# A change to a kernel

A Trainium2 kernel in raw Bass. Each change is traced through the code before it is run; then its result is given, and at the end why.

## The inputs

From the reference program:

~~~python
D_MODEL = 1024
BATCH = 1
SEQ = 256
DEPTH = 2
N_A_LAYERS = DEPTH // 2
N_B_LAYERS = DEPTH - N_A_LAYERS
POOL_WINDOWS = (2, 4, 8, 16)
N_POOL_GROUPS = len(POOL_WINDOWS)
POOL_GROUP = D_MODEL // N_POOL_GROUPS
HEAD_DIM = 64
N_HEADS = D_MODEL // HEAD_DIM
MOBA_BLOCK = 256
MOBA_TOPK = 3
Q_BLOCK = 128
NUM_BUCKETS = 32
MAX_DISTANCE = 128
D_FF = -(-8 * D_MODEL // (3 * 256)) * 256
EPS = 1e-6
N_MIXERS = 4
N_HEADS_GROUP = D_MODEL // (N_MIXERS * HEAD_DIM)
GROUP_WIDTH = N_HEADS_GROUP * HEAD_DIM
MIX_WIDTH = N_MIXERS * GROUP_WIDTH
Q_BLK = 128
GRID_W = 64
NA_ROWS = 8
NA_COLS = 16
DIFF_QK_DIM = HEAD_DIM // 2
DIL_PATTERNS = ((128, 1), (512, 4), (2048, 16))
MLA_Q_RANK = D_MODEL // 4
MLA_KV_RANK = D_MODEL // 8
MLA_NOPE = HEAD_DIM
MLA_ROPE = HEAD_DIM // 2
MLA_V = HEAD_DIM
ROPE_THETA = 10000.0
T5_BUCKETS = 32
T5_MAX_DIST = 1024
T5_HEADS = 2 * N_HEADS_GROUP
D_FF_2 = ((8 * D_MODEL + 3 * 256 - 1) // (3 * 256)) * 256
_drawn_inputs = setup_inputs
def setup_inputs(seed=0):
    out = dict(first_inputs(seed))
    for name, value in second_inputs(seed + 1).items():
        if name != "x":
            out[name + "_2"] = value
    return out
def setup_inputs(seed=0):
    import zlib
    import numpy as np
    out = dict(_drawn_inputs(seed))
    spreads = {}
    factors = {'kv_norm': 2.668, 'na_rpb_2': 4.45, 'mla_q_norm_2': 8.0, 'mla_kv_norm_2': 6.864}
    for name, (base, spread) in spreads.items():
        noise = np.random.default_rng([zlib.crc32(name.encode()), seed]).standard_normal(out[name].shape)
        drawn = base * np.exp(spread * noise) if base else spread * noise
        out[name] = __import__('jax').numpy.asarray(drawn.astype(out[name].dtype))
    for name, factor in factors.items():
        out[name] = (out[name] * factor).astype(out[name].dtype)
    return out
~~~

## The kernel

This version passes the check below. Parts that the changes do not touch are left out, as marked.

~~~python
import math
from contextlib import ExitStack
import numpy as np
import concourse.bass as bass
from concourse import mybir
F32 = mybir.dt.float32
F32R = mybir.dt.float32r
ALU = mybir.AluOpType
ACT = mybir.ActivationFunctionType
AX_X = mybir.AxisListType.X
P = 128
T = 256
D = 1024
TT = T // P
KC = D // P
HALF = 512
DFF = 2816
FB = 256
# ... lines 19 to 26 left out
HD = 64
# ... lines 28 to 30 left out
MLA_D = HD + ROPE
# ... lines 32 to 53 left out
def shape_constants():
# ... lines 55 to 82 left out
    first = np.clip(c - 8, 0, 48)[:, None]
    inside = (c[None, :] >= first) & (c[None, :] < first + 16)
# ... lines 85 to 92 left out
def moba_script():
    def unit(n):
        return [("unit", n), ("split", n + 2), ("proj", n)]
    s = [("kv_h",), ("pair", 0), ("split", 2), ("q_norm",), ("proj", 1), ("split", 3), ("q_h",)]
    for n in range(2, 6):
        s += [("unit", n)] + ([("split", n + 2)] if n > 2 else [("split", 4)]) + [("proj", n)]
# ... lines 99 to 104 left out
    s += S(0, 1) + unit(6) + TH(0, 1) + S(2, 3) + unit(7) + TH(2, 3) + V(0)
    s += S(4, 5) + unit(8) + TH(4, 5) + S(6, 7) + [("tile", 9, 0), ("split", 11)] + TH(6, 7) + V(1)
    s += S(8, 9) + [("tile", 9, 1), ("proj", 10)] + TH(8, 9) + S(10, 11) + [("unit", 11), ("split", 12), ("proj", 11)] + TH(10, 11) + V(2)
    s += S(12, 13) + [("unit", 12), ("split", 13), ("split", 14)] + TH(12, 13) + S(14, 15) + unit(13) + TH(14, 15) + V(3)
    s += unit(14) + [("unit", 15)]
    return s
def mix_script():
    s = []
    def unit(n):
        return [("unit", n), ("split", n + 2), ("proj", n)]
    def S(*x):
        return [("S", i) for i in x]
    def N(*x):
        return [("N", i) for i in x]
    def TH(*x):
# ... lines 120 to 126 stand in the diff
    s += TH(4, 5) + S(8, 9) + TH(6, 7) + V(4, 5) + S(10, 11) + N(8, 9, 10, 11) + unit(8)
    s += TH(8, 9) + S(12, 13) + V(6, 7) + [("O", 1)] + V(8, 9) + S(14, 15) + N(12, 13) + [("O_lo", 1)] + N(14, 15) + unit(9)
    s += TH(10, 11) + [("scores", 16), ("scores", 17)] + V(10, 11) + [("diff_stats",), ("exps", 16), ("exps", 17)] + N(16, 17) + [("diff_norm",)] + unit(10)
    s += [("diff_T",)] + S(18, 19) + N(18, 19) + TH(12) + unit(11)
    s += TH(13, 14) + V(12, 13) + TH(15) + unit(12)
    s += V(14, 15) + [("O", 3), ("O_lo", 3)] + unit(13) + [("unit", 14)]
    return s
def bass_two_stacks(nc, a, c, out):
    ctx = ExitStack()
    with ctx:
        def sb(name, shape, dt=F32):
            return ctx.enter_context(nc.sbuf_tensor(name, shape, dt))
        def sem(name):
            return ctx.enter_context(nc.semaphore(name))
# ... lines 141 to 148 left out
        o_hi = sb("o_hi", [P, KC + 2, T], F32R)
        o_lo = sb("o_lo", [P, KC + 2, T], F32R)
        qall = sb("qall", [P, KC, T])
        qg = sb("qg", [P, 2, 2, T])
        kg = sb("kg", [P, 2, 2, T])
        vg = sb("vg", [P, 2, TT, 4 * HD])
        bias = sb("bias", [P, 5120])
        pr = sb("pr", [P, 8, 2, T])
# ... lines 157 to 184 left out
        wukv = sb("wukv", [P, 4, 2, HD])
        band_flat = qall[:, :, :].rearrange("p k t -> p (k t)")
        band = band_flat[:, 0:4 * BAND_W]
        band_s = [band_flat[:, (1 + i) * 4 * BAND_W:(2 + i) * 4 * BAND_W] for i in range(TT)]
        gain_rows = xn[0:KC, 0, 0:P]
        onehots = bias[0:T5_ROW + NBUCKET + 1, 0:SEQ_D]
        vecs = bias[:, SEQ_D:2 * SEQ_D]
        pool_y = pr[:, 0:4, :, :].rearrange("p i a b -> p i (a b)")
        rpb_pad = pr[:, 6, 0, 0:P]
# ... lines 194 to 199 stand in the diff
        up32 = pr[:, 5, :, :]
        def latq(t):
            return xn[:, 0, t * MLA_QR:(t + 1) * MLA_QR]
        kv_sq = xn[:, 0, 512:768]
        latT = xn[:, 1, 0:768].rearrange("p (c t) -> p c t", c=3)
# ... lines 205 to 211 left out
        banks = ctx.enter_context(nc.psum_tensor("bank", [P, 8, HALF], F32))
        bank = [banks[:, i, :] for i in range(8)]
# ... lines 214 to 216 left out
        raw_in = [sem(f"raw_in{i}") for i in range(SLOTS)]
        hi_ready, lo_ready, units_used = sem("hi_ready"), sem("lo_ready"), sem("units_used")
        x_in = [sem("x_in0"), sem("x_in1")]
        small_in, scale_in, ident_in = sem("small_in"), sem("scale_in"), sem("ident_in")
        pool_w_in, pool_hi, pool_lo, pool_out = sem("pool_w_in"), sem("pool_hi"), sem("pool_lo"), sem("pool_out")
        gain_turned, gcol_ready, last_square = sem("gain_turned"), sem("gcol_ready"), sem("last_square")
        table_in, onehot_in = sem("table_in"), sem("onehot_in")
        layer_in = [sem("layer_in0"), sem("layer_in1")]
        gains_in = [sem("gains_in0"), sem("gains_in1")]
# ... lines 226 to 232 stand in the diff
        acc_ready = sem("acc_ready")
        scaled_ready = sem("scaled_ready")
        gate_sum, up_sum = sem("gate_sum"), sem("up_sum")
        silu_ready, glu_ready, act_hi, act_ready = sem("silu_ready"), sem("glu_ready"), sem("act_hi"), sem("act_ready")
        act_tile0 = sem("act_tile0")
        gate_up_tile0, act_transposed = sem("gate_up_tile0"), sem("act_transposed")
        proj_out, pair_tile0 = sem("proj_out"), sem("pair_tile0")
        scores, maxed, exped, summed, normed = sem("scores"), sem("maxed"), sem("exped"), sem("summed"), sem("normed")
        transposed, pt_ready, pv_done = sem("transposed"), sem("pt_ready"), sem("pv_done")
        out_hi, out_lo = sem("out_hi"), sem("out_lo")
        mla_sq, mla_ms, mla_rs, mla_lat, mla_t, mla_tT = (sem("mla_sq"), sem("mla_ms"), sem("mla_rs"),
                                                          sem("mla_lat"), sem("mla_t"), sem("mla_tT"))
        kv_sum, kv_mean, kv_rsqrt, kv_bcast, kv_lat = sem("kv_sum"), sem("kv_mean"), sem("kv_rsqrt"), sem("kv_bcast"), sem("kv_lat")
        mla_g, mla_rope, mla_qk, mla_copied = sem("mla_g"), sem("mla_rope"), sem("mla_qk"), sem("mla_copied")
        d_sq, d_red, d_ms, d_rs, d_n = sem("d_sq"), sem("d_red"), sem("d_ms"), sem("d_rs"), sem("d_n")
        lam_r, lam_x, lam_done, vchain = sem("lam_r"), sem("lam_x"), sem("lam_done"), sem("vchain")
        pool_d, rpb_in, ones_set, zeros_set = sem("pool_d"), sem("rpb_in"), sem("ones_set"), sem("zeros_set")
        fin, stored = sem("fin"), sem("stored")
# ... lines 251 to 273 left out
        for l in range(2):
            i0, q0, _ = stage_items(l)
            nt = 0
            for ev in mix_script():
                if ev[0] == "T":
                    first = item_of_head(ev[1])
                    for i in range(first, first + (2 if 8 <= ev[1] < 12 else 1)):
                        freed[i0 + i] = q0 + nt + 1
# ... lines 282 to 288 left out
        def mix_bank(n):
            return (6 if n in (2, 3) else 4) + n % 2
# ... lines 291 to 332 left out
        def _(sp):
            def load(src, n, b=0, slot=None):
# ... lines 335 to 337 left out
                dst = raw[:, s, :]
                if tuple(src.shape)[1:] == (KC, 160):
                    dst = raw[:, s, 0:KC * 160]
                dst = dst.rearrange("p (k n) -> p k n", k=src.shape[1])
                sp.dma_start(dst, src).then_inc(raw_in[s], 16)
# ... lines 343 to 377 left out
            for part, landed in enumerate((pool_w_in, raw_in[0])):
                sp.dma_start(pool_w[:, 4 * part:4 * part + 4, :],
                             a["pool_w"][:, 2 * part:2 * part + 2].rearrange("a g (k p) n -> p (a g k) n", p=P)).then_inc(landed, 16)
# ... lines 381 to 431 left out
            for l in range(2):
                for n in range(15):
# ... lines 434 to 436 left out
                    if 1 <= n < 5:
                        if n == 1:
                            sp.wait_ge(*((exped, 16 + 8) if l else (normed, 16)))
                        load_na(l, n - 1)
                    if n == 5 and l == 0:
                        for i, dst in ((0, bias_diff), (1, bias_dil)):
                            sp.dma_start(dst, bass.AP(vec_dram, (16 + 4 * i) * SEQ_D, [[1, P], [SEQ_D, 4], [1, 384]])).then_inc(bias2_in, 16)
# ... lines 444 to 462 left out
        def _(pool):
# ... lines 464 to 477 left out
                pool.tensor_tensor(rstd[:, t:t + 1], msq[:, t:t + 1], neghalf[:, 0:1], ALU.pow).then_inc(rstd_ready, 1)
            def mask_na(l):
                pool.wait_ge(na_in, 256 * (l + 1))
                if l == 0:
                    pool.wait_ge(small_in, 14 * 16)
                for q in range(2):
# ... lines 484 to 505 stand in the diff
                rsqrt(v)
            for t in range(TT):
                pool.wait_ge(msq_ready, tile_no(5, t) + 1)
                pool.tensor_tensor(rstd[:, t:t + 7:6], msq[:, t:t + 7:6], neghalf[:, 0:2], ALU.pow).then_inc(rstd_ready, 2)
            mix(0)
# ... lines 511 to 516 left out
        def _(act):
            def split(n, b=0):
# ... lines 519 to 522 left out
                if n in (MIX_U[0] + 1, MIX_U[1] + 1):
                    for dst, src in kr_parts(whi[:, s, :], raw[:, s, :]):
                        i = act.activation(dst, src, ACT.Copy)
# ... lines 526 to 538 left out
            def h_out(j, t, h):
                dst = o_hi if j == 3 else h_hi
                act.wait_ge(xT_ready, 4 * (HT_NO[j] - 1) + 2 * t + h + 1)
                act.activation(dst[:, 4 * h:4 * h + 4, t * P:(t + 1) * P],
# ... lines 543 to 557 left out
            def ffn(f):
# ... lines 559 to 578 left out
                def first_act_hi():
                    act.wait_ge(act_transposed, f + 1)
                    act.activation(o_hi[:, 0:2, :], bank[ACC[2]][:, :].rearrange("p (c k) -> p c k", c=2), ACT.Copy).then_inc(act_hi, 1)
# ... lines 582 to 607 left out
            def proj_copy(no, n, dst, bk, scale=1.0):
                act.wait_ge(units_used, n + 1)
                act.activation(dst, bk, ACT.Copy, scale=scale).then_inc(proj_out, 1)
            def exps(i, item, biased, width0=T):
                act.wait_ge(maxed, i + 1)
# ... lines 613 to 618 left out
                e.then_inc(exped, 1)
# ... lines 620 to 632 left out
            def pool_whi(part):
                act.wait_ge((pool_w_in, raw_in[0])[part], 16)
                cols = slice(part * UNIT // 2, (part + 1) * UNIT // 2)
                act.activation(whi[:, 0, cols], raw[:, 0, cols], ACT.Copy).then_inc((pool_hi, hi_ready)[part], 1)
# ... lines 637 to 646 left out
            for ev in moba_script():
# ... lines 648 to 654 left out
                elif k == "proj" and ev[1] < 12:
                    n = ev[1]
                    bk = bank[6 if n == 2 else 4 + n % 2]
                    if n in MOBA_V:
# ... lines 659 to 665 left out
                        i.then_inc(proj_out, 2)
# ... lines 667 to 669 left out
                    else:
                        g = MOBA_K.index(n)
                        if g >= 2:
                            act.wait_ge(scores, 4 * g - 4)
# ... lines 674 to 682 left out
            def mix(l):
                i0, q0, p0 = stage_items(l)
                hd0 = 16 + 16 * l
                u0 = MIX_U[l]
                if l == 0:
                    done = [16]
                    def next_square(src, t, h, acc):
                        act.wait_ge(squares, done[0])
                        act.activation(junk[:, :], src[:, t, h * HALF:(h + 1) * HALF], ACT.Square, scale=1.0 / 32,
                                       accum_out=acc[:, t, h:h + 1]).then_inc(squares, 1)
                        done[0] += 1
# ... lines 694 to 716 left out
                for ev in mix_script():
# ... lines 718 to 720 left out
                    elif k == "proj":
                        n = ev[1]
                        bk = bank[mix_bank(n)]
# ... lines 724 to 731 left out
                        elif n == 1:
                            act.wait_ge(units_used, u0 + 2)
                            act.activation(kv_sq, bk[:, 0:T], ACT.Square, scale=MLA_KVR ** -0.5).then_inc(mla_sq, 1)
                        elif n < 11:
                            g, kind = MIX_PROJ[n]
                            par = (g + 1) % 2
# ... lines 738 to 743 stand in the diff
                            if kind < 2 and g == 2:
                                act.wait_ge(scores, i0 + 8)
                            if kind == 2 and g:
                                act.wait_ge(pv_done, hd0 + 4 * g)
                            proj_copy(n, u0 + n, dst, bk[:, :], scale)
                    elif k == "mla_T":
# ... lines 750 to 754 left out
                    elif k == "mla_G":
                        act.wait_ge(mla_g, 3 * l + 1)
                        for c2 in range(2):
                            act.activation(qall[0:HD, 2 * c2:2 * c2 + 2, :], bank[c2][0:HD, :].rearrange("p (c k) -> p c k", c=2),
                                           ACT.Copy, scale=MLA_D ** -0.5)
                        act.wait_ge(mla_g, 3 * l + 2)
                        for c2 in range(2):
                            act.activation(qall[0:HD, 4 + 2 * c2:6 + 2 * c2, :], bank[2 + c2][0:HD, :].rearrange("p (c k) -> p c k", c=2), ACT.Copy)
                        act.wait_ge(mla_g, 3 * l + 3)
                        act.activation(vg[:, 0].rearrange("p a b -> p (a b)"), bank[6][:, :], ACT.Copy).then_inc(mla_copied, 1)
                    elif k in ("S", "exps"):
                        exps(i0 + ev[1], ev[1], ev[1] >= 4)
# ... lines 767 to 769 left out
                    elif k == "diff_stats":
                        act.wait_ge(pv_done, hd0 + 12)
                        act.activation(dsquare, bank[6][:, :], ACT.Square, scale=HD ** -0.5).then_inc(d_sq, 1)
                    elif k == "diff_T":
                        act.wait_ge(transposed, q0 + nt + 1)
                        act.wait_ge(lam_done, 2)
                        act.activation(o_hi[:, 2:4, :], bank[2 + (q0 + nt) % 2][:, :].rearrange("p (c k) -> p c k", c=2),
# ... lines 777 to 789 left out
        def _(dve):
# ... lines 791 to 795 left out
            def split(n, b=0):
                s = slot_of(n)
                dve.wait_ge(hi_ready, n + 1 + 3 * b)
                if n in (MIX_U[0] + 1, MIX_U[1] + 1):
                    parts = zip(kr_parts(wlo[:, s, :], raw[:, s, :]), kr_parts(whi[:, s, :], raw[:, s, :]))
# ... lines 801 to 803 left out
                else:
                    dve.tensor_tensor(wlo[:, s, :], raw[:, s, :], whi[:, s, :].bitcast(F32), ALU.subtract).then_inc(lo_ready, 1)
# ... lines 806 to 818 left out
            def normalise(j, t, h):
# ... lines 820 to 825 left out
                dst = x if j == 5 else xn
                done = x_ready if j == 5 else fin if j == 10 else xn_ready
                dve.scalar_tensor_tensor(out=dst[:, t, cols], in0=x[:, t, cols], scalar=rstd[:, t:t + 1],
                                         in1=gains[:, j % 2, cols], op0=ALU.mult, op1=ALU.mult).then_inc(done, 1)
            def h_lo_out(j, t, h):
                dst, hi = (o_lo, o_hi) if j == 3 else (h_lo, h_hi)
                dve.wait_ge(hT_hi, 4 * HT_NO[j] + 2 * t + h + 1)
                cols = (slice(None), slice(4 * h, 4 * h + 4), slice(t * P, (t + 1) * P))
                dve.tensor_tensor(dst[cols], bank[2 * t + h][:, :].rearrange("p (c k) -> p c k", c=4),
                                  hi[cols].bitcast(F32), ALU.subtract).then_inc(hT_lo, 1)
# ... lines 836 to 879 left out
            def lambdas():
# ... lines 881 to 886 left out
                for l in range(2):
# ... lines 888 to 890 left out
                    dve.tensor_scalar(subln_s[:, l:l + 1], subln[:, l:l + 1], 1.0 - init, None, ALU.mult).then_inc(lam_done, 1)
                dve.wait_ge(lam_done, 2)
            def ffn(f):
                u0, e0, g0 = FFN_U[f], NB * f, (NB - 1) * f
                j = [1, 4, 7, 9][f]
                def pool_scale(t, h):
# ... lines 897 to 903 left out
                    dve.tensor_tensor(pool_y[:, no, :], bank[ACC[no]][:, :],
                                      pt[:, h, :], ALU.mult).then_inc(pool_out, 1)
# ... lines 906 to 961 left out
                def first_act_lo():
                    dve.wait_ge(act_hi, e0 + 1)
                    dve.tensor_tensor(o_lo[:, 0:2, :], bank[ACC[2]][:, :].rearrange("p (c k) -> p c k", c=2),
                                      o_hi[:, 0:2, :].bitcast(F32), ALU.subtract).then_inc(act_ready, 1)
# ... lines 966 to 975 left out
                def glu(b, par):
# ... lines 977 to 979 left out
                    dve.tensor_tensor(act32, sil, up32.rearrange("p a b -> p (a b)"), ALU.mult).then_inc(glu_ready, 1)
# ... lines 981 to 987 left out
                    dve.tensor_tensor(lo, act32, hi.bitcast(F32), ALU.subtract).then_inc(act_ready, 1)
                def last_glu():
# ... lines 990 to 995 left out
                    for t in range(TT):
                        tok = slice(t * P, (t + 1) * P)
                        i = dve.tensor_reduce(up3[:, :, tok], halves(2)[:, :, tok, :], AX_X, ALU.add)
                        if t == 0:
                            then_wait(i)
                            then_wait(dve.tensor_tensor(act3[:, :, tok], sil3[:, :, tok], up3[:, :, tok], ALU.mult))
                            then_wait(dve.tensor_copy(o_hi[:, 0:2, tok], act3[:, :, tok]))
                        else:
                            i.then_inc(up_sum, 1)
                            dve.wait_ge(up_sum, g0 + b)
                            dve.tensor_tensor(act3[:, :, tok], sil3[:, :, tok], up3[:, :, tok], ALU.mult).then_inc(glu_ready, 1)
                            dve.wait_ge(glu_ready, e0 + b + 1)
                            dve.tensor_copy(o_hi[:, 0:2, tok], act3[:, :, tok]).then_inc(act_hi, 1)
                            dve.wait_ge(act_hi, e0 + b + 1)
                        dve.tensor_tensor(o_lo[:, 0:2, tok], act3[:, :, tok], o_hi[:, 0:2, tok].bitcast(F32),
                                          ALU.subtract).then_inc(act_ready if t else act_tile0, 1)
# ... lines 1012 to 1035 left out
            def maxima(i, biases, width0=T):
                s = i % 8
                dve.wait_ge(scores, i + 1)
                if i >= 8:
                    dve.wait_ge(transposed, T_BEFORE[i])
                if biases is None:
                    dve.tensor_reduce(negmax[:, s, :], bank[i % 2][:, :].rearrange("p (q k) -> p q k", q=2), AX_X,
                                      ALU.max, negate=True).then_inc(maxed, 1)
# ... lines 1044 to 1048 left out
                e.then_inc(maxed, 1)
            def normal(i, width0=T, lam=None):
                s = i % 8
                dve.wait_ge(exped, i + 1)
# ... lines 1053 to 1058 left out
                else:
                    then_wait(dve.tensor_scalar(rsum[:, s, :], rsum[:, s, :], lam, None, ALU.mult))
# ... lines 1061 to 1065 left out
            def o_low(no, bk, chunk):
                dve.wait_ge(out_hi, no + 1)
                dve.tensor_tensor(o_lo[:, chunk:chunk + 2, :], bank[bk][:, :].rearrange("p (c k) -> p c k", c=2),
                                  o_hi[:, chunk:chunk + 2, :].bitcast(F32), ALU.subtract).then_inc(out_lo, 1)
            dve.memset(o_lo[:, 0:2, :].bitcast(F32), 0.0).then_inc(zeros_set, 1)
# ... lines 1071 to 1073 left out
            def scaled_band(t):
# ... lines 1075 to 1077 left out
                dve.tensor_scalar(band_s[t], band, rstd[:, t:t + 1], None, ALU.mult).then_inc(xn_ready, 2)
# ... lines 1079 to 1086 left out
            def pool_wlo(part):
                dve.wait_ge((pool_hi, hi_ready)[part], 1)
                cols = slice(part * UNIT // 2, (part + 1) * UNIT // 2)
                dve.tensor_tensor(wlo[:, 0, cols], raw[:, 0, cols], whi[:, 0, cols].bitcast(F32),
                                  ALU.subtract).then_inc((pool_lo, lo_ready)[part], 1)
# ... lines 1092 to 1127 left out
            def final_norm_1():
                gx, gz = gains[:, 1, :], gains[:, 0, :]
                def scaled(t, h):
# ... lines 1131 to 1135 left out
                    dve.tensor_tensor(xn[:, t, cols], x[:, t, cols], gx[:, cols], ALU.mult).then_inc(scaled_ready, 1)
                def mean_squares(t):
# ... lines 1138 to 1142 left out
                    then_wait(dve.tensor_scalar(msq[:, 6 + t:7 + t], msq[:, t:t + 1], EPS, usq[:, t, 0:1], ALU.mult, ALU.add))
                    dve.tensor_tensor(msq[:, 6 + t:7 + t], msq[:, 6 + t:7 + t], usq[:, t, 1:2], ALU.add).then_inc(msq_ready, 1)
                def mixer_input(t, h):
# ... lines 1146 to 1149 left out
                    dve.scalar_tensor_tensor(out=xn[:, t, cols], in0=xn[:, t, cols], scalar=rstd[:, 6 + t:7 + t],
                                             in1=gz[:, cols], op0=ALU.mult, op1=ALU.mult).then_inc(xn_ready, 1)
                def residual_out(t, h):
                    cols = slice(h * HALF, (h + 1) * HALF)
                    dve.scalar_tensor_tensor(out=x[:, t, cols], in0=x[:, t, cols], scalar=rstd[:, t:t + 1],
                                             in1=gx[:, cols], op0=ALU.mult, op1=ALU.mult).then_inc(x_ready, 1)
# ... lines 1156 to 1179 left out
            def mix(l):
                i0, q0, p0 = stage_items(l)
# ... lines 1182 to 1187 left out
                for ev in mix_script():
# ... lines 1189 to 1191 left out
                    elif k == "proj" and ev[1] == 1:
# ... lines 1193 to 1195 left out
                        for t in range(TT):
                            e = dve.tensor_scalar(latq(t), bank[4][:, t * T:(t + 1) * T], rstd[:, 2 + t:3 + t], None, ALU.mult)
                        e.then_inc(mla_lat, 1)
                        dve.wait_ge(mla_sq, 3 * l + 3)
                        for r in range(2):
                            rr = slice(64 + 32 * r, 96 + 32 * r)
                            e = dve.tensor_tensor(ropet[64:96, r, 0:T], bank[5][rr, T:2 * T], rope[rr, 1, :], ALU.mult)
                        e.then_inc(mla_rope, 1)
                        dve.wait_ge(mla_rope, 4 * l + 1)
                        if l:
                            dve.wait_ge(scores, i0 - 16)
                        dve.tensor_tensor(qall[64:96, 4:8, :], ropet[64:96, 0, 0:T].unsqueeze(1).broadcast_to([32, 4, T]),
                                          ropet[64:96, 1, 0:T].unsqueeze(1).broadcast_to([32, 4, T]), ALU.add).then_inc(mla_rope, 1)
                    elif k == "mla_T":
                        dve.wait_ge(kv_sum, l + 1)
                        dve.tensor_scalar(msq[:, 4:6], bank[1][:, 0:TT], EPS, None, ALU.add).then_inc(kv_mean, 1)
                    elif k == "mla_B":
                        dve.wait_ge(kv_bcast, l + 1)
                        then_wait(dve.tensor_copy(latT[:, 2, :], bank[3][:, 0:T]))
                        dve.scalar_tensor_tensor(out=latT[:, 2, :], in0=bank[5][:, 0:T], scalar=mlag[:, l, 2:3], in1=latT[:, 2, :],
                                                 op0=ALU.mult, op1=ALU.mult).then_inc(kv_lat, 1)
                    elif k == "mla_G":
                        dve.wait_ge(mla_g, 3 * l + 1)
                        dve.wait_ge(mla_rope, 4 * l + 2)
                        for c2 in range(2):
                            for r in range(2):
                                rr = slice(64 + 32 * r, 96 + 32 * r)
                                e = dve.tensor_tensor(ropet[64:96, r, :].rearrange("p (c k) -> p c k", c=2),
                                                      bank[c2][rr, :].rearrange("p (c k) -> p c k", c=2),
                                                      rope[rr, 0, :].unsqueeze(1).broadcast_to([32, 2, T]), ALU.mult)
# ... lines 1226 to 1231 left out
                    elif k in ("S", "scores"):
# ... lines 1233 to 1241 left out
                                dve.wait_ge(bias2_in, 32)
                            t5 = bias_diff[:, (i - 8) // 2, :] if i < 16 else bias_dil[:, i - 16, :]
                            b = [down_from(t5, T - 1, T), down_from(t5, T + P - 1, T)]
                        maxima(i0 + i, b)
                    elif k == "N":
# ... lines 1247 to 1252 stand in the diff
                        dve.scalar_tensor_tensor(out=diff_lo[n].bitcast(F32R).rearrange("p a b -> p (a b)"), in0=bank[mix_bank(n)][:, :],
                                                 scalar=1.0 if n == 5 else ROPE ** -0.5,
                                                 in1=diff_hi[n].rearrange("p a b -> p (a b)"),
                                                 op0=ALU.mult, op1=ALU.subtract).then_inc(diff_low, 1)
                    elif k == "diff_stats":
                        dve.wait_ge(d_sq, l + 1)
                        dve.tensor_reduce(dsq[:, :], dsquare.rearrange("p (g n) -> p g n", n=HD), AX_X, ALU.add).then_inc(d_red, 1)
                        dve.wait_ge(d_red, l + 1)
                        dve.tensor_scalar(dms[:, :], dsq[:, :], EPS, None, ALU.add).then_inc(d_ms, 1)
                    elif k == "diff_norm":
                        dve.wait_ge(d_rs, l + 1)
                        dve.tensor_tensor(dno.rearrange("p (g n) -> p g n", n=HD), bank[6][:, :].rearrange("p (g n) -> p g n", n=HD),
                                          drs[:, :].unsqueeze(2).broadcast_to([P, 8, HD]), ALU.mult).then_inc(d_n, 1)
                    elif k == "diff_T":
                        q = q0 + T_DIFF
                        dve.wait_ge(pt_ready, q + 1)
                        dve.scalar_tensor_tensor(out=o_lo[:, 2:4, :].rearrange("p a b -> p (a b)"), in0=bank[2 + q % 2][:, :],
                                                 scalar=subln_s[:, l:l + 1],
                                                 in1=o_hi[:, 2:4, :].bitcast(F32).rearrange("p a b -> p (a b)"),
                                                 op0=ALU.mult, op1=ALU.subtract).then_inc(out_lo, 1)
# ... lines 1273 to 1286 left out
        def _(pe):
            def three(dst, ahi, alo, bhi, blo, first, last):
                pe.matmul(dst, ahi, bhi, start=first, stop=False)
                pe.matmul(dst, ahi, blo, start=False, stop=False)
                return pe.matmul(dst, alo, bhi, start=False, stop=last)
# ... lines 1292 to 1327 left out
            def first_token_major(n, bk, t, j):
                hi, lo = w8(n)
                pe.wait_ge(lo_ready, n + 1)
                dst = bank[bk][:, t * FB:(t + 1) * FB]
# ... lines 1332 to 1423 left out
            for s in range(TT):
                parts = [(P + 16, P, 16), (16, P + 16, P - 16)] if s else [(0, 0, P + 16)]
# ... lines 1426 to 1453 left out
            def ffn(f):
# ... lines 1455 to 1476 left out
                def first_act_transposes():
                    pe.wait_ge(glu_ready, e0 + 1)
                    for jj in range(2):
                        for t in range(TT):
                            mm = pe.transpose(bank[ACC[2]][:, jj * T + t * P:jj * T + (t + 1) * P],
                                              pr[:, 1, t, jj * P:(jj + 1) * P], ident[:, :])
                    mm.then_inc(act_transposed, 1)
                def gate_up(b, off):
                    for u, summed in enumerate((gate_sum, up_sum)):
# ... lines 1486 to 1491 left out
                def down(b, par, k, first=False, last=False):
# ... lines 1493 to 1495 left out
                    return residual(used_slot, 2 * par, O, first, last)
                gate_up(1, 1)
                used(down(0, 0, u0 + 4, first=True))
# ... lines 1499 to 1519 left out
            ffn(0)
            def scores_of(i, q, k, causal, bank_free):
                if i >= 2:
                    pe.wait_ge(bank_free, i - 1)
                for qt in range(2):
# ... lines 1525 to 1530 stand in the diff
                at = 0
                for kt in range(2):
                    for qt in range(2):
                        if causal and kt > qt:
                            continue
                        mm = pe.transpose(bank[2 + q % 2][:, at:at + P], pr[:, i % 8, qt, kt * P:(kt + 1) * P], ident[:, :])
                        at += P
                mm.then_inc(transposed, 1)
            def head_out(head, q, h, bk, v, causal):
                pe.wait_ge(pt_ready, q + 1)
                rows = slice((h % 2) * HD, (h % 2) * HD + HD)
                c0 = (h // 2) * T
                p = pt[:, head % 4, :]
                pe.matmul(bank[bk][rows, c0:c0 + T], v[:, 0, h * HD:(h + 1) * HD], p[:, 0:T], start=True, stop=False)
                if causal:
                    mm = pe.matmul(bank[bk][rows, c0 + P:c0 + T], v[:, 1, h * HD:(h + 1) * HD], p[:, T:T + P], start=False, stop=True)
                else:
                    mm = pe.matmul(bank[bk][rows, c0:c0 + T], v[:, 1, h * HD:(h + 1) * HD], p[:, T:2 * T], start=False, stop=True)
# ... lines 1549 to 1554 left out
            for ev in moba_script():
# ... lines 1556 to 1558 left out
                elif k == "tile":
                    n, t = ev[1:]
                    if t:
                        pe.wait_ge(proj_out, 9)
                        value_tile(MOBA_U + n, 4, 1).then_inc(units_used, 2)
                    else:
                        pe.wait_ge(proj_out, 8)
                        pe.wait_ge(lo_ready, MOBA_U + n + 2)
                        value_tile(MOBA_U + n, 5, 0).then_inc(pair_tile0, 1)
                elif k == "unit":
# ... lines 1569 to 1577 left out
                    elif n == 3:
                        pe.wait_ge(proj_out, 2)
                        used(first_feature_major(u, 5, O, 3))
                    elif n < 12:
                        pe.wait_ge(proj_out, n if n == 11 else n - 1)
# ... lines 1583 to 1585 left out
                    elif n < 14:
                        if n == 12:
                            pe.wait_ge(proj_out, 12)
# ... lines 1589 to 1594 left out
                elif k == "S":
                    i = ev[1]
                    g, h = i // 4, i % 4
                    rows = slice((h % 2) * HD, (h % 2) * HD + HD)
                    pe.wait_ge(proj_out, max(MOBA_Q[g], MOBA_K[g]) + 1)
# ... lines 1600 to 1603 left out
                elif k == "V":
                    i = ev[1]
                    g = i // 4
                    if i % 4 == 0:
                        pe.wait_ge(proj_out, 2 if g < 2 else 11)
                        if g == 2:
                            pe.wait_ge(out_lo, 1)
                        if g == 3:
                            pe.wait_ge(maxed, 16)
                    head_out(i, i, i % 4, 0 if g == 3 else 6 + g % 2, vg[:, g % 2], True)
            ffn(1)
            def mix(l):
                i0, q0, p0 = stage_items(l)
# ... lines 1617 to 1623 left out
                for ev in mix_script():
                    k = ev[0]
                    if k == "unit":
# ... lines 1627 to 1631 left out
                        if 4 <= n < 11:
                            pe.wait_ge(proj_out, p0 + n - 3)
                        if n in (6, 7):
                            pe.wait_ge(diff_low, 2 * l + n - 5)
# ... lines 1636 to 1656 left out
                        elif n < 13:
                            if n == 11:
                                pe.wait_ge(proj_out, p0 + 9)
# ... lines 1660 to 1667 left out
                    elif k == "mla_T":
# ... lines 1669 to 1679 left out
                    elif k == "mla_B":
# ... lines 1681 to 1685 left out
                    elif k == "mla_G":
# ... lines 1687 to 1689 left out
                            for kc in range(2):
                                mm = pe.matmul(bank[h // 2][:, (h % 2) * T:(h % 2 + 1) * T], wuq[:, kc, h, :], latT[:, kc, :],
                                               start=(kc == 0), stop=(kc == 1))
                        mm.then_inc(mla_g, 1)
                        pe.wait_ge(kv_lat, l + 1)
                        for h in range(4):
# ... lines 1696 to 1702 stand in the diff
                    elif k in ("S", "scores"):
                        i = ev[1]
                        if i == 0:
                            pe.wait_ge(mla_copied, l + 1)
                            pe.wait_ge(mla_rope, 4 * l + 4)
                        if i < 4:
                            q, kk = qall[0:MLA_D, i, :], qall[0:MLA_D, 4 + i, :]
                        else:
                            g = 0 if i < 8 else 1 if i < 16 else 2
# ... lines 1712 to 1724 stand in the diff
                        pe.wait_ge(normed, i0 + item + (2 if 8 <= h < 12 else 1))
                        if nt == T_DIFF + 2:
                            pe.wait_ge(out_lo, OUT_LO[l][2] + 1)
                        transpose_head(q0 + nt, i0 + item, False)
                        t_of[h] = q0 + nt
                        nt += 1
                    elif k == "V":
# ... lines 1732 to 1734 left out
                        if h % 4 == 0:
                            if g:
                                pe.wait_ge(proj_out, p0 + (5, 6, 9)[g - 1])
                            if g == 2:
                                pe.wait_ge(out_lo, OUT_LO[l][0] + 1)
                            if g == 3:
                                pe.wait_ge(maxed, i0 + 20)
                        if g == 2:
                            pe.wait_ge(pt_ready, t_of[h] + 1)
                            p = pt[:, (hd0 + h) % 4, :]
                            for qt in range(2):
                                for kt in range(2):
                                    mm = pe.matmul(bank[6][:, qt * T + (h % 4) * HD:qt * T + (h % 4 + 1) * HD],
                                                   p[:, kt * T + qt * P:kt * T + (qt + 1) * P],
                                                   vg[:, par, kt, (h % 4) * HD:(h % 4 + 1) * HD], start=(kt == 0), stop=(kt == 1))
# ... lines 1750 to 1752 left out
                    elif k == "diff_T":
# ... lines 1754 to 1756 left out
                        for cc in range(2):
                            for qt in range(2):
                                mm = pe.transpose(bank[2 + q % 2][:, cc * T + qt * P:cc * T + (qt + 1) * P],
                                                  dno[:, qt * T + cc * P:qt * T + (cc + 1) * P], ident[:, :])
# ... lines 1761 to 1790 left out
~~~

## The check

Each version is built for the chip and then run in the instruction-level simulator with its race detector on. The run must end, and the outputs must be finite and agree with the reference within bounds. A version can fail by a data race, a semaphore race, a deadlock, NaN or inf, wrong values, a read of memory that it has not written, or a refusal by the build. The simulator fills memory that was never written with NaN and refuses most reads of bytes that still belong to an earlier tile.

## Change 1, to the kernel above

~~~diff
--- before.py
+++ after.py
@@ -120,7 +120,7 @@
         return [("T", i) for i in x]
     def V(*x):
         return [("V", i) for i in x]
-    s += unit(0) + unit(1) + unit(2) + [("mla_T",)] + unit(3) + [("mla_B",), ("mla_G",)] + unit(4)
+    s += unit(0) + unit(1) + unit(2) + [("near_low", 2), ("mla_T",)] + unit(3) + [("near_low", 3), ("mla_B",), ("mla_G",)] + unit(4)
     s += S(0, 1) + [("diff_low", 4)] + N(0, 1) + unit(5)
     s += TH(0, 1) + S(2, 3) + [("diff_low", 5)] + N(2, 3) + unit(6)
     s += TH(2, 3) + S(4, 5) + V(0, 1, 2, 3) + [("O", 0)] + S(6, 7) + N(4, 5) + [("O_lo", 0)] + N(6, 7) + unit(7)
@@ -194,6 +194,10 @@
         diff_hi = {4: qg[:, 0, :, :], 5: kg[:, 0, :, :]}
         diff_lo = {4: xn[:, 1, 0:HALF].rearrange("p (c n) -> p c n", c=2), 5: xn[:, 1, HALF:D].rearrange("p (c n) -> p c n", c=2)}
         DIFF_SLOT = [0, 1, 2, 3, 4, 5, 8, 9]
+        near_hi = {2: kg[:, 1, :, :], 3: qg[:, 1, :, :]}
+        near_lo = {2: pr[:, 7, :, :], 3: pr[:, 6, :, :]}
+        NEAR_SLOT = [4, 5, 8, 9]
+        NEAR_LOW_SLOT = [6, 7, 2, 3]
         sil = pr[:, 0, :, :].rearrange("p a b -> p (a b)")
         act32 = pr[:, 1, :, :].rearrange("p a b -> p (a b)")
         gate32 = pr[:, 4, :, :]
@@ -226,7 +230,8 @@
         band_in = sem("band_in")
         scratch_out, bias_in, bias2_in, na_in = sem("scratch_out"), sem("bias_in"), sem("bias2_in"), sem("na_in")
         na_ready = sem("na_ready")
-        diff_low, diff_in = sem("diff_low"), sem("diff_in")
+        diff_low, diff_in, diff_in2 = sem("diff_low"), sem("diff_in"), sem("diff_in2")
+        near_low, near_in = sem("near_low"), sem("near_in")
         consts_set, pad_set, vec_done, vec_out = sem("consts_set"), sem("pad_set"), sem("vec_done"), sem("vec_out")
         x_ready, squares, msq_ready, rstd_ready = sem("x_ready"), sem("squares"), sem("msq_ready"), sem("rstd_ready")
         xn_ready, xT_ready, hT_hi, hT_lo = sem("xn_ready"), sem("xT_ready"), sem("hT_hi"), sem("hT_lo")
@@ -484,22 +489,40 @@
                     for h in range(4):
                         v = bias_na[:, q, h, :].rearrange("p (a b) -> p a b", a=4)
                         pool.tensor_tensor(v, v, nmask[:, :].unsqueeze(1).broadcast_to([P, 4, 64]), ALU.add).then_inc(na_ready, 1)
-            def load_diff(l, n):
-                pool.wait_ge(diff_low, 2 * l + n - 3)
+            def load_near(l, n):
+                pool.wait_ge(near_low, 2 * l + n - 1)
+                to, parts = (o_lo, (near_hi, near_hi)) if n == 2 else (o_hi, (near_hi, near_lo))
+                for b, part in enumerate(parts):
+                    for r in range(2):
+                        pool.dma_start(to[HD * b:HD * b + HD, NEAR_SLOT[r]:NEAR_SLOT[2 + r] + 1:4, :],
+                                       part[n][HD * r:HD * r + HD].bitcast(F32R)).then_inc(near_in, 16)
+                if n == 2:
+                    for r in range(2):
+                        for c_ in range(2):
+                            pool.dma_start(o_lo[0:HD, NEAR_LOW_SLOT[2 * c_ + r], :],
+                                           near_lo[2][HD * r:HD * r + HD, c_, :].bitcast(F32R)).then_inc(near_in, 16)
+            def load_diff(n, c_, rows, done):
                 to, order = (o_lo, (diff_hi, diff_hi, diff_lo)) if n == 5 else (o_hi, (diff_hi, diff_lo, diff_hi))
                 for b, part in enumerate(order):
-                    for r in range(4):
-                        first, second = DIFF_SLOT[r], DIFF_SLOT[r + 4]
-                        pool.dma_start(to[32 * b:32 * b + 32, first:second + 1:second - first, :],
-                                       part[n][32 * r:32 * r + 32]).then_inc(diff_in, 16)
+                    for r in rows:
+                        pool.dma_start(to[32 * b:32 * b + 32, DIFF_SLOT[4 * c_ + r], :],
+                                       part[n][32 * r:32 * r + 32, c_, :]).then_inc(done, 16)
             def mix(l):
                 pool.wait_ge(mla_ms, l + 1)
                 pool.tensor_tensor(rstd[:, 2:4], msq[:, 2:4], neghalf[:, 0:2], ALU.pow).then_inc(mla_rs, 1)
                 pool.wait_ge(kv_mean, l + 1)
                 pool.tensor_tensor(rstd[:, 4:6], msq[:, 4:6], neghalf[:, 0:2], ALU.pow).then_inc(kv_rsqrt, 1)
+                load_near(l, 2)
                 mask_na(l)
-                load_diff(l, 4)
-                load_diff(l, 5)
+                load_near(l, 3)
+                pool.wait_ge(diff_low, 2 * l + 1)
+                load_diff(4, 0, range(4), diff_in)
+                pool.wait_ge(diff_low, 2 * l + 2)
+                load_diff(5, 0, range(2), diff_in)
+                pool.wait_ge(scores, 16 + 20 * l + 8)
+                load_diff(5, 0, range(2, 4), diff_in)
+                load_diff(4, 1, range(4), diff_in2)
+                load_diff(5, 1, range(4), diff_in2)
                 pool.wait_ge(d_ms, l + 1)
                 pool.tensor_tensor(drs[:, :], dms[:, :], neghalf[:, :], ALU.pow).then_inc(d_rs, 1)
             for v in range(4):
@@ -738,6 +761,8 @@
                             dst = (kg, qg, vg)[kind][:, par].rearrange("p a b -> p (a b)")
                             if n in diff_hi:
                                 dst = diff_hi[n].bitcast(F32R).rearrange("p a b -> p (a b)")
+                            if n in near_hi:
+                                dst = near_hi[n].bitcast(F32R).rearrange("p a b -> p (a b)")
                             scale = 1.0
                             if kind == 1:
                                 scale = (ROPE if g == 1 else HD) ** -0.5
@@ -1247,6 +1272,13 @@
                         i = ev[1]
                         second = 8 <= i < 16 and i % 2
                         normal(i0 + i, T, neglam[:, l:l + 1] if second else None)
+                    elif k == "near_low":
+                        n = ev[1]
+                        dve.wait_ge(proj_out, p0 + n - 1)
+                        dve.scalar_tensor_tensor(out=near_lo[n].bitcast(F32R).rearrange("p a b -> p (a b)"), in0=bank[mix_bank(n)][:, :],
+                                                 scalar=1.0 if n == 2 else HD ** -0.5,
+                                                 in1=near_hi[n].rearrange("p a b -> p (a b)"),
+                                                 op0=ALU.mult, op1=ALU.subtract).then_inc(near_low, 1)
                     elif k == "diff_low":
                         n = ev[1]
                         dve.wait_ge(proj_out, p0 + n - 1)
@@ -1525,6 +1557,13 @@
                     w = P if causal and qt == 0 else T
                     mm = pe.matmul(bank[i % 2][:, qt * T:qt * T + w], q[:, qt * P:(qt + 1) * P], k[:, 0:w], start=True, stop=True)
                 mm.then_inc(scores, 1)
+            def near_scores(i, slot, low_slot, bank_free):
+                pe.wait_ge(bank_free, i - 1)
+                for qt in range(2):
+                    dst = bank[i % 2][:, qt * T:(qt + 1) * T]
+                    pe.matmul(dst, o_hi[:, slot, qt * P:(qt + 1) * P], o_lo[:, slot, :], start=True, stop=False)
+                    mm = pe.matmul(dst, o_hi[0:HD, slot, qt * P:(qt + 1) * P], o_lo[0:HD, low_slot, :], start=False, stop=True)
+                mm.then_inc(scores, 1)
             def transpose_head(q, i, causal):
                 if q >= 2:
                     pe.wait_ge(pt_ready, q - 1)
@@ -1696,7 +1735,7 @@
                             mm = pe.matmul(bank[2 + h // 2][0:HD, (h % 2) * T:(h % 2 + 1) * T], wukv[:, h, 0, :], latT[:, 2, :],
                                            start=True, stop=True)
                         mm.then_inc(mla_g, 1)
-                        pe.wait_ge(proj_out, p0 + 1)
+                        pe.wait_ge(near_low, 2 * l + 1)
                         for t in range(TT):
                             mm = pe.matmul(bank[6][:, t * T:(t + 1) * T], latT[:, 2, tile(t)], wukv[:, :, 1, :], start=True, stop=True)
                         mm.then_inc(mla_g, 1)
@@ -1712,13 +1751,20 @@
                             pe.wait_ge(proj_out, p0 + 3 * g + 2)
                             par = (g + 1) % 2
                             if g == 1:
-                                pe.wait_ge(diff_in, 16 * 24 * (l + 1))
+                                if i < 12:
+                                    pe.wait_ge(diff_in, 16 * (24 * l + (24 if i >= 10 else 18)))
+                                else:
+                                    pe.wait_ge(diff_in2, 16 * 24 * (l + 1))
                                 q, kk = o_hi[0:96, DIFF_SLOT[i - 8], :], o_lo[0:96, DIFF_SLOT[i - 8], :]
                             else:
                                 h = i % 4
                                 rows = slice((h % 2) * HD, (h % 2) * HD + HD)
                                 q, kk = qg[rows, par, h // 2, :], kg[rows, par, h // 2, :]
-                        scores_of(i0 + i, q, kk, False, exped if 2 <= i < 6 else maxed)
+                        if 4 <= i < 8:
+                            pe.wait_ge(near_in, 16 * 12 * (l + 1))
+                            near_scores(i0 + i, NEAR_SLOT[i - 4], NEAR_LOW_SLOT[i - 4], exped if i < 6 else maxed)
+                        else:
+                            scores_of(i0 + i, q, kk, False, exped if 2 <= i < 6 else maxed)
                     elif k == "T":
                         h = ev[1]
                         item = h if h < 8 else 8 + 2 * (h - 8) if h < 12 else h + 4
~~~

### Trace

1. The diff, hunk by hunk.
 - `mix_script`: `near_low` 2 and 3 events added before `mla_T` and before `mla_B`.
 - Views: `near_hi` on `kg[:,1]`/`qg[:,1]`, `near_lo` on `pr[:,7]`/`pr[:,6]`, slot lists 4,5,8,9 and 6,7,2,3.
 - Semaphores `diff_in2`, `near_low`, `near_in`.
 - Pool: `load_near`; `load_diff` cut by half and by rows; new order in `mix`.
 - ACT: projections 2 and 3 write float32r views.
 - DVE: `near_low` subtraction from the mix bank into `pr`.
 - PE: `near_scores`, reading `o_hi`/`o_lo` into bank `i % 2`.
 - PE `mla_G`: bank 6 write waits `near_low` instead of `proj_out`.
 - PE scores: waits `diff_in` 18 or 24 DMAs, `diff_in2`, `near_in`.

2. Script and banks. `mix_bank(2)` is 6 and `mix_bank(3)` is 7. ACT copies, then DVE waits `proj_out >= p0 + n - 1` and reads the same bank, so ACT and DVE do not collide. The value product to bank 6 waits `near_low >= 2*l + 1`, which follows both the ACT copy and the DVE read. That wait is stronger than the one it replaced. The DVE events stand before `mla_T` and `mla_B`, and need only units 2 and 3, already issued by PE. No cycle appears.

3. Layout. Is each head paired correctly? For r=0 the slice is 4:9:4, giving slots 4 and 8 for c=0 and 1. For r=1 it gives 5 and 9. Head h = r + 2c finds `NEAR_SLOT[h]`. The low slots are indexed 2c+r: 6,7,2,3. Rows 0-63 of `o_hi` hold Q hi, rows 64-127 Q lo; both halves of `o_lo` hold K hi. The first matmul gives hi·hi plus lo·hi, the second hi·lo on 64 rows. Scale `HD ** -0.5` matches the ACT scale for g=0. Values are right.

4. `near_in` count. n=2 issues 2·2 plus 4 = 8 DMAs; n=3 issues 4. That is 12, and the wait is `16 * 12 * (l + 1)`. The second layer's increments follow the first layer's use through `near_low`. The total is exact.

5. Slot reuse in `o_hi`/`o_lo`. First diff half: `load_diff(4, 0, ...)` writes `o_hi` slots 0-3, which near scores do not read. `load_diff(5, 0, range(2), ...)` writes `o_lo` 0 and 1, also free of near data. `o_lo` slots 2 and 3 hold near K lo for items 6 and 7, and their overwrite waits `scores >= 16 + 20*l + 8`, meaning items 0..7 are scored. Slots 4,5,8,9 follow the same wait. The write-after-read hazards there close.

6. `diff_in`, layer 0. Pool issues 4 rows × 3 parts = 12 DMAs, then 2 × 3 = 6, total 18 (288). Then it waits scores 24 and issues 2 × 3 = 6 more on the same `diff_in`, total 24 (384). PE at items 8 and 9 waits `16 * (24*l + 18)` = 288; at 10 and 11 it waits 384. Can the late six count towards 288? The gate for the late six is score item 7 (scores = 24). PE's wait for item 8 comes after item 7 and is not ordered before the late issue. Pool never waits for the first 18 to land.

7. So when item 7 completes, Pool may start DMAs 19-24 while some of 1-18 are still in flight. With the first 18 not all fully landed and early increments of the late DMAs filling the count, `diff_in` can read 288, and PE proceeds to `o_lo[0:96, 0, :]` with one of its row blocks possibly missing. The Trainium skill's DMA page says DMAs on one queue do not complete in issue order, and that two in flight sharing a semaphore can let an earlier wait pass on the later one's increments. Does another wait prove 1-18 landed? `near_in` covers other DMAs, issued earlier; the score gate covers only reads of `near` slots. Nothing printed does. Hidden lines cannot be ruled in by guess, but PE's own printed branch is the first use of this count. A wait that different increments can meet stands, in the first mix.

8. `diff_in2`. It has 12 + 12 = 24 DMAs and a wait of 384·(l+1). The next layer's ones come after use. This one is exact, in contrast with `diff_in`.

9. `pr` reuse. `near_lo` sits in `pr[:,7]` and `pr[:,6]`, read by Pool's DMAs. Score probabilities for item i live in `pr[:, i % 8]`, as `transpose_head` reads them. Layer 0: i0 = 16, so items 6 and 7 take slots 6 and 7, scored after the `near_in` wait by PE. Closed there.

10. Layer 1: i0 = 36. Item 2 is 38, slot 6; item 3 is 39, slot 7. Their scores take the `scores_of` branch with no `near_in` wait, and stand in the script before item 4. ACT's exps of 38 then write `pr[:,6]` while `load_near(1, 3)`, issued only after `mask_na(1)`, may still read it; slot 7 likewise. `near_in` is new and its only waiter is PE at items 4..7, so hidden unchanged lines cannot wait on it. This is an unordered read and write, in the second mix.

11. Remaining reuse. `kg[:,1]` and `qg[:,1]` are rewritten for g=2 after `scores >= i0 + 8`, behind the `near_in` wait of item 4. DVE reads one PSUM input and writes SBUF, which is legal; the DMAs do not cast, since both sides are float32r. The low-slot pair 6,7 serves items 4 and 5 only. The chunk that output 0 takes is left out of the print; its `O_lo` event follows N(4,5).

12. Weighing. Two ordering faults remain: `diff_in` at 288 shared with six later DMAs, met at item 8 of mix 0, and the `pr[:,6]`/`pr[:,7]` overwrite, met at items 2 and 3 of mix 1. Both are missing orderings on every schedule. The shared count comes earlier in the run, so the forecast is a semaphore race first, with the data race as the nearest alternative.

Verdict before the run: it fails with a semaphore race (chance of passing: 7 in 100).

### Result

The version failed with a semaphore race.

~~~text
SemaphoreRace: PE (I-6147) waits for semaphore $131 diff_in >= 288, which can be met by Pool (I-528) (incremented it to 16), Pool (I-529) (incremented it to 32), Pool (I-530) (incremented it to 48), Pool (I-531) (incremented it to 64), Pool (I-532) (incremented it to 80), Pool (I-533) (incremented it to 96), Pool (I-534) (incremented it to 112), Pool (I-535) (incremented it to 128), Pool (I-536) (incremented it to 144), Pool (I-537) (incremented it to 160), Pool (I-538) (incremented it to 176), Pool (I-539) (incremented it to 192), Pool (I-541) (incremented it to 208), Pool (I-542) (incremented it to 224), Pool (I-543) (incremented it to 240), Pool (I-544) (incremented it to 256), Pool (I-545) (incremented it to 272), Pool (I-546) (incremented it to 288) and also by Pool (I-534) (incremented it to 112), Pool (I-535) (incremented it to 128), Pool (I-536) (incremented it to 144), Pool (I-5
~~~

## Trying a fix

Steps 6 and 7 found it: I-528 to I-546 make the 18 increments to 288, and the cut second list, starting at I-534, fits the late six replacing early ones. Pool must wait for 288 before issuing those six. Step 10's overwrite is mended too.

~~~diff
--- before.py
+++ after.py
@@ -520,4 +520,5 @@
                 pool.wait_ge(diff_low, 2 * l + 2)
                 load_diff(5, 0, range(2), diff_in)
+                pool.wait_ge(diff_in, 16 * (24 * l + 18))
                 pool.wait_ge(scores, 16 + 20 * l + 8)
                 load_diff(5, 0, range(2, 4), diff_in)
@@ -1746,4 +1747,6 @@
                             pe.wait_ge(mla_rope, 4 * l + 4)
                         if i < 4:
+                            if i == 2 and l:
+                                pe.wait_ge(near_in, 16 * 12 * (l + 1))
                             q, kk = qall[0:MLA_D, i, :], qall[0:MLA_D, 4 + i, :]
                         else:
~~~

Pool's wait orders the late six increments after the 18 that PE counts, at 288 and at 672. The near_in wait at 384 puts the exps of items 38 and 39 behind the reads of pr[:,6] and pr[:,7]. A deadlock would need those DMAs to depend on item 38; mask_na(1) likely needs only earlier work. Left-out reuse of o_hi, o_lo or xn is the remaining risk. Chance of passing: 80 in 100.

The patched version passed the check.

The run confirms that the patched version passes, not that each hunk is needed: the two were never run apart, and it was not run on a chip. Pool's wait cures the shared count and gives up the overlap of the late six with the first 18. "Pool must wait for 288" is too strong: a separate semaphore would do, and mix 1's count is 672. The `near_in` wait cures step 10's overwrite and gives up items 2 and 3 overlapping those loads; "likely needs only earlier work" guesses at left-out lines.

## Why change 1 failed

A DMA's increment that a wait on a DMA semaphore does not count is safe only when ordered after the wait or after the increments it counts. The late six on `diff_in` were ordered after neither, which fits the message, and the Trainium skill's DMA page warns of DMAs in flight that share one semaphore. Before the change PE's wait at each of items 8 to 15 was for all 24, `16 * 24 * (l + 1)`, so no uncounted DMA of the same mix existed. By that page a chip is exposed too: PE could read `o_hi` or `o_lo` slots before their rows land (not run).

The trace in hindsight. Steps 6 and 7 decided it, and their counts hold; the message settles step 7's doubt about another ordering wait.

Step 11 is false where it says "the DMAs do not cast, since both sides are float32r". The sources in `load_diff` carry no bitcast there, and the Trainium skill's DMA page says that a float32r destination always casts, which GpSimd's queue permits. The slip did not bear on the result.

Step 10's second fault is not in the message, and no run tested it alone. Its arithmetic holds, using i0 = 36, whose definition is left out, though Pool's `16 + 20 * l` supports it. The patched version orders that reuse with PE's `near_in` wait at item 2 of mix 1.

To carry over. When one full wait on a DMA semaphore is split into staged thresholds, check for each threshold that every later DMA on that semaphore is ordered after the wait, or after the increments that it counts; otherwise the count does not say which transfers landed.
